# A change to a kernel

A Trainium2 kernel in raw Bass for eight cores. Each change is traced through the code before it is run; then its result is given, and at the end why.

## The inputs

From the reference program:

~~~python
D_MODEL = 1024
BATCH = 8
SEQ = 4096
DEPTH = 4
POOL_WIDTH = D_MODEL // 2
POOL_WINDOWS = (2, 4, 8, 16)
N_POOL_GROUPS = 4
POOL_GROUP = POOL_WIDTH // N_POOL_GROUPS
POOL_MAX_WINDOW = 16
CONV_WIDTH = D_MODEL // 2
CONV_KERNEL = 31
LRU_WIDTH = D_MODEL
LRU_HEADS = 4
LRU_BLOCK = LRU_WIDTH // LRU_HEADS
LRU_CONV = 4
LRU_C = 8.0
N_BRANCHES = 3
IN_WIDTH = 2 * POOL_WIDTH + 3 * CONV_WIDTH + 2 * LRU_WIDTH + N_BRANCHES * D_MODEL
EPS = 1e-6
kernel_name = "hybrid_pool_conv_rglru_gated_trunk"
def setup_inputs(seed: int = 0) -> dict:
    key = jax.random.key(seed)
    ks = jax.random.split(key, 24)
    f32 = jnp.float32
    def nrm(k, shape, fan_in):
        return jax.random.normal(k, shape, f32) * (fan_in ** -0.5)
    def small(k, shape, s=0.01):
        return jax.random.normal(k, shape, f32) * s
    a0 = jax.random.uniform(ks[17], (DEPTH, LRU_WIDTH), f32, 0.9, 0.999)
    sig = a0 ** (1.0 / LRU_C)
    lru_lambda = jnp.log(sig) - jnp.log1p(-sig)
    return {
        "x": jax.random.normal(ks[0], (BATCH, SEQ, D_MODEL), f32),
        "norm_pre": 1.0 + small(ks[1], (DEPTH, D_MODEL), 0.05),
        "w_in": nrm(ks[2], (DEPTH, D_MODEL, IN_WIDTH), D_MODEL),
        "pool_w": nrm(ks[3], (DEPTH, N_POOL_GROUPS, POOL_GROUP, POOL_GROUP), POOL_GROUP),
        "pool_scale": 1.0 + small(ks[4], (DEPTH, POOL_WIDTH), 0.05),
        "w_pool_out": nrm(ks[5], (DEPTH, POOL_WIDTH, D_MODEL), POOL_WIDTH),
        "conv_dw": nrm(ks[6], (DEPTH, CONV_KERNEL, CONV_WIDTH), CONV_KERNEL),
        "conv_b": small(ks[7], (DEPTH, CONV_WIDTH)),
        "conv_ln_g": 1.0 + small(ks[8], (DEPTH, CONV_WIDTH), 0.05),
        "conv_ln_b": small(ks[9], (DEPTH, CONV_WIDTH)),
        "w_conv_out": nrm(ks[10], (DEPTH, CONV_WIDTH, D_MODEL), CONV_WIDTH),
        "lru_conv_w": nrm(ks[11], (DEPTH, LRU_CONV, LRU_WIDTH), LRU_CONV),
        "lru_conv_b": small(ks[12], (DEPTH, LRU_WIDTH)),
        "lru_wa": nrm(ks[13], (DEPTH, LRU_HEADS, LRU_BLOCK, LRU_BLOCK), LRU_BLOCK),
        "lru_ba": small(ks[14], (DEPTH, LRU_WIDTH)),
        "lru_wx": nrm(ks[15], (DEPTH, LRU_HEADS, LRU_BLOCK, LRU_BLOCK), LRU_BLOCK),
        "lru_bx": small(ks[16], (DEPTH, LRU_WIDTH)),
        "lru_lambda": lru_lambda,
        "w_lru_out": nrm(ks[18], (DEPTH, LRU_WIDTH, D_MODEL), LRU_WIDTH),
        "w_out": nrm(ks[19], (DEPTH, D_MODEL, D_MODEL), D_MODEL),
        "norm_post": 1.0 + small(ks[20], (DEPTH, D_MODEL), 0.05),
    }
~~~

## The kernel

This version passes the check below. Parts that the changes do not touch are left out, as marked.

~~~python
import numpy as np
import concourse.bass as bass
import concourse.mybir as mybir
from concourse.bass_utils import run_bass_kernel_spmd
F32 = mybir.dt.float32
F32R = mybir.dt.float32r
BF16 = mybir.dt.bfloat16
AF = mybir.ActivationFunctionType
ALU = mybir.AluOpType
D = 1024
SEQ = 4096
DEPTH = 4
T = 512
NKT = 8
INW = 7680
EPS = 1e-6
NVL = 132
NCONST = 1952
NPH = 4
NG = 16
NSH = 9
HIST = 8
CH = 4096
RING = 5
NSQ = 5
NBF = 6
NCF = 2
NPK = 23
PK_USED = [CH] * 15 + [512, CH, CH, CH, CH, CH, CH, CH]
NSC = 27
SC_USED = PK_USED + [CH] * 4
SETS = {AF.Silu: (1,), AF.Tanh: (1, 2), AF.Exp: (3, 2), AF.Ln: (3,)}
class Op:
    __slots__ = ("eng", "fn", "deps", "order", "sig", "val", "dma_key", "uid", "cost", "lat", "table",
                 "succ", "left", "ready", "due")
    def __init__(self, eng, fn, dma_key=None, uid=0, cost=0.3, lat=0.0, table=()):
        self.eng = eng
        self.fn = fn
# ... lines 39 to 44 left out
        self.cost = cost
        self.lat = lat
        self.table = table
        self.succ = []
        self.left = 0
        self.ready = 0.0
        self.due = 1e18
class Prog:
    ENGS = ("pe", "act", "dve", "pool", "sp")
# ... lines 54 to 59 left out
    def _dep(self, op, prod, raw):
# ... lines 61 to 67 left out
        if prod not in op.deps:
            op.deps.append(prod)
    def add(self, eng, fn, reads=(), writes=(), dma_key=None, cost=0.3, lat=0.0, table=()):
        self.n += 1
        op = Op(eng, fn, dma_key, self.n, cost, lat, table)
        for k in reads:
            b = self.bufs.setdefault(k, {"w": [], "r": []})
            for w in b["w"]:
                self._dep(op, w, True)
        for k in writes:
            b = self.bufs.setdefault(k, {"w": [], "r": []})
            for w in b["w"]:
                self._dep(op, w, False)
            for r in b["r"]:
                self._dep(op, r, False)
        for k in reads:
            self.bufs[k]["r"].append(op)
        for k in writes:
            b = self.bufs[k]
            b["w"] = [op]
            b["r"] = []
        self.all.append(op)
        return op
    def arrange(self):
# ... lines 92 to 107 left out
        wait = {e: [] for e in self.ENGS}
        table = 0
        dma_free = 0.0
        for o in self.all:
            if o.left == 0:
                wait[o.eng].append(o)
        done = 0
        self.span = 0.0
        while done < len(self.all):
            best, at = None, 1e18
            for e in self.ENGS:
                if wait[e]:
                    x = max(free[e], min(o.ready for o in wait[e]))
                    if x < at:
                        best, at = e, x
            assert best is not None, "no order"
            ready = [o for o in wait[best] if o.ready <= at + 1e-9]
            if best == "act":
                o = min(ready, key=lambda o: (o.due + (6.0 if o.table and table not in o.table else 0.0), o.uid))
# ... lines 127 to 143 left out
            for s in o.succ:
                s.ready = max(s.ready, at + cost if s.eng == best == "pe" else end + (0.15 if s.eng != best else 0.07))
                s.left -= 1
                if s.left == 0:
                    wait[s.eng].append(s)
    def emit(self, nc, sems, final_waits):
        for e in self.ENGS:
# ... lines 151 to 158 left out
        engs = {"pe": "tensor", "act": "scalar", "dve": "vector", "pool": "gpsimd", "sp": "sync"}
        def run(ename):
            def body(eng):
                waited = {}
                for op in self.ops[ename]:
                    need = {}
                    for d in op.deps:
                        key = d.dma_key if d.dma_key is not None else d.eng
                        need[key] = max(need.get(key, 0), d.val)
                    for key, val in need.items():
                        if waited.get(key, 0) >= val:
                            continue
                        eng.wait_ge(sems[key], val)
                        waited[key] = val
                    ins = op.fn(eng)
                    if op.dma_key is not None:
                        ins.then_inc(sems[op.dma_key], 16)
                    elif op.sig:
                        ins.then_inc(sems[ename], 1)
                if ename == "sp":
                    for key in final_waits:
                        if key in self.dma_cnt:
                            eng.wait_ge(sems[key], self.dma_cnt[key])
            return body
        with nc.Block() as block:
# ... lines 184 to 186 left out
def build_nc(n_tiles=SEQ // T, depth=DEPTH, debug=False):
    ntok = n_tiles * T
    nc = bass.Bass("TRN2", target_bir_lowering=False, dynamic_dma_scratch_size=1024)
    xT = nc.dram_tensor("xT", [NKT, 128, ntok], F32, kind="ExternalInput").ap()
    wpk = nc.dram_tensor("wpk", [depth, NPK, 128, CH], F32, kind="ExternalInput").ap()
    vecs_d = nc.dram_tensor("vecs", [128, DEPTH * NVL], F32, kind="ExternalInput").ap()
    cst_d = nc.dram_tensor("cst", [128, NCONST], F32, kind="ExternalInput").ap()
    oT = nc.dram_tensor("oT", [NKT, 128, ntok], F32, kind="ExternalOutput").ap()
    wsc = nc.dram_tensor("wsc", [depth, NSC, 128, CH], BF16, kind="Internal").ap()
    xsc = nc.dram_tensor("xsc", [NKT, 128, ntok], F32, kind="Internal").ap()
    P = Prog()
    import contextlib
    es = contextlib.ExitStack()
    with es:
        def sb(name, shape, dt):
            return es.enter_context(nc.sbuf_tensor(name, shape, dt))
        X = sb("X", [128, 2, NKT, T], F32)
        H = sb("H", [128, 2, NKT, T], BF16)
        UP = sb("UP", [128, 4, T], BF16)
        UC = sb("UC", [128, 4, T], BF16)
        UL = sb("UL", [128, 8, T], BF16)
        MB = sb("MB", [128, 8, T], BF16)
        M = sb("M", [128, 8, T], F32)
        RSTD = sb("RSTD", [128, 2, T], F32)
        PTOKS = sb("PTOKS", [128, T], BF16)
        HST = sb("HST", [128, 8], F32)
        C = sb("C", [128, 4, NPH, 128], BF16)
        CP = sb("CP", [128, NG, HIST + 128], BF16)
        SIL = MB[:, 0:4, :].rearrange("p f (g n) -> p f g n", g=4)
        M8 = sb("M8", [128, NG, NPH, 32], BF16)
        TAP = sb("TAP", [128, NG * NSH * NPH], BF16)
        EB = sb("EB", [128, 32], BF16)
        BONES = sb("BONES", [128, 128], F32R)
        R = sb("R", [128, 8, T + 4], BF16)
        FP = sb("FP", [128, 12, T], F32)
        FS = sb("FS", [128, 2, T], F32)
        PT = sb("PT", [128, 4, T], BF16)
        BP = sb("BP", [128, NBF, T], BF16)
        RNG = sb("RNG", [128, RING, CH], BF16)
        VEC = sb("VEC", [128, DEPTH * NVL], F32)
        DV = sb("DV", [128, DEPTH * 40], F32)
        TMPV = sb("TMPV", [128, 4 * 32], F32)
        ONES = sb("ONES", [128, 128], F32R)
        EPSD = sb("EPSD", [128, 4], F32)
        SQ = sb("SQ", [128, NSQ, T], F32R)
        LNA = sb("LNA", [128, 4, T], F32R)
        CF = sb("CF", [128, NCF, T], F32)
        BAND = sb("BAND", [128, 12, 128], BF16)
        PS = es.enter_context(nc.psum_tensor("PS", [128, 8, T], F32))
        dma_keys = (["xi0", "xi1", "xo0", "xo1", "vec", "cst", "cst1", "cst3", "tap", "cn", "pw"] + [f"xf{i}" for i in range(NKT)] + [f"xl{i}" for i in range(NKT)] + [f"cp{i}" for i in range(4)] + [f"wb{i}" for i in range(RING)]
                    + [f"ring{i}" for i in range(RING)] + [f"rc{i}" for i in range(RING)] + [f"wc{i}" for i in range(4)])
        sems = {k: es.enter_context(nc.semaphore(k)) for k in ["pe", "act", "dve", "pool", "sp"] + dma_keys}
        rot = {"b": 0, "p": 0, "c": 0, "q": 0, "wc": 0}
        def turn(kind, n):
            i = rot[kind] % n
            rot[kind] += 1
            return i
        def btile():
            i = turn("b", NBF)
            return BP[:, i, :], f"BP{i}"
        def qtile():
            i = turn("q", NSQ)
            return SQ[:, i, :], f"SQ{i}"
        def pbank():
            i = turn("p", 7)
            return PS[:, i, :], f"PS{i}"
        def mm(out, lhsT, rhs, start, stop, reads, writes, n=512):
            return P.add("pe", lambda e: e.matmul(out, lhsT, rhs, start=start, stop=stop), reads, writes,
                         cost=0.0025 + n * 0.00042, lat=0.2)
        def act(out, in_, func, reads, writes, bias=None, scale=None, n=512):
            kw = {}
            if bias is not None:
                kw["bias"] = bias
            if scale is not None:
                kw["scale"] = scale
            return P.add("act", lambda e: e.activation(out, in_, func, **kw), reads, writes,
                         cost=0.06 + n * 0.00086, lat=0.2, table=SETS.get(func, ()))
        def vcost(eng, n):
            return 0.1 + n * 0.0011 if eng == "dve" else 0.2 + n * 0.0021
        def tt(eng, out, in0, in1, op, reads, writes, n=512):
            return P.add(eng, lambda e: e.tensor_tensor(out, in0, in1, op), reads, writes, cost=vcost(eng, n), lat=0.1)
        def ts(eng, out, in0, s1, op0, reads, writes, s2=None, op1=None, n=512):
            if op1 is None:
                return P.add(eng, lambda e: e.tensor_scalar(out, in0, s1, None, op0), reads, writes, cost=vcost(eng, n), lat=0.1)
            return P.add(eng, lambda e: e.tensor_scalar(out, in0, s1, s2, op0, op1), reads, writes, cost=vcost(eng, n), lat=0.1)
        def stt(out, in0, scalar, in1, op0, op1, reads, writes, n=512):
            return P.add("dve", lambda e: e.scalar_tensor_tensor(out, in0, scalar, in1, op0, op1), reads, writes,
                         cost=vcost("dve", n), lat=0.1)
        def cp(eng, out, in_, reads, writes, n=512):
            return P.add(eng, lambda e: e.tensor_copy(out, in_), reads, writes, cost=vcost(eng, n), lat=0.1)
        def dma(out, in_, key, reads, writes, eng="sp", mb=1.0):
            return P.add(eng, lambda e: e.dma_start(out=out, in_=in_), reads, writes, dma_key=key,
                         cost=1.0 if eng == "pool" else 0.1, lat=3.5 * mb)
        dma(VEC[:], vecs_d[:, :], "vec", [], ["VEC"], mb=0.4)
        dma(BAND[:].rearrange("p a b -> p (a b)"), cst_d[:, 256:1792], "cst1", [], ["BAND"], eng="pool", mb=0.5)
        dma(EB[:], cst_d[:, 1792:1824], "cst3", [], ["EB"], eng="pool", mb=0.1)
        P.add("dve", lambda e: e.memset(FS[:, 0, 0:128], 1.0), [], ["FS0"], cost=0.2)
        cp("dve", ONES[:], FS[:, 0, 0:128], ["FS0"], ["ONES"], n=128)
        P.add("dve", lambda e: e.memset(FS[:, 1, 0:128], 0.0), [], ["FS1"])
        for q in range(NPH):
            P.add("dve", lambda e, q=q: e.memset(FS[q * 32:(q + 1) * 32, 1, q * 32:(q + 1) * 32], 1.0), [], ["FS1"])
        cp("dve", BONES[:], FS[:, 1, 0:128], ["FS1"], ["BONES"], n=128)
        P.add("pool", lambda e: e.memset(EPSD[:, 0:1], float(D * EPS)), [], ["EPSD"])
# ... lines 290 to 292 left out
        EPSH = sb("EPSH", [128, 1], F32)
# ... lines 294 to 314 left out
        def taps(l):
            dma(TAP[:], wpk[l, 15, :, 512:512 + NG * NSH * NPH], "tap", [], ["TAP"], eng="pool", mb=0.3)
        def last_shift(l):
            tt("dve", M8[:].rearrange("p g q f -> p (g q) f"), EB[:].unsqueeze(1).broadcast_to([128, 64, 32]),
               TAP[:, 512:576].unsqueeze(2).broadcast_to([128, 64, 32]), ALU.mult, ["EB", "TAP"], ["M8"], n=2048)
        nslot = [0]
        def next_chunk(l, t, c):
# ... lines 322 to 343 left out
            return RNG[:, s, :], key
        def fold(l):
            wt, wtk = RNG[:, nslot[0] % RING, :], f"RNG{nslot[0] % RING}"
            dma(wt, wpk[l, 0], f"rc{nslot[0] % RING}", [], [wtk], eng="pool", mb=2)
            nslot[0] += 1
            s = nslot[0] % RING
            out, ok = RNG[:, s, :], f"RNG{s}"
            nslot[0] += 1
            pw, pwk = btile()
            dma(pw, wpk[l, 15, :, 0:512], "pw", [], [pwk], eng="pool", mb=0.3)
            for kt in range(NKT):
                ps, pk = pbank()
                for g in range(4):
                    mm(ps[:, g * 128:(g + 1) * 128], wt[:, g * 1024 + kt * 128:g * 1024 + (kt + 1) * 128], pw[:, g * 128:(g + 1) * 128],
                       True, True, [wtk, pwk], [pk], n=128)
                act(out[:, kt * 512:(kt + 1) * 512], ps, AF.Copy, [pk], [ok])
            dma(wsc[l, 0], out, f"wb{s}", [ok], [f"WSC{l}_0"])
            return out, ok
        def cast_weights(l, c, when):
            used = SC_USED[c]
            q = turn("wc", 4)
            dma(wsc[l, c, :, 0:used], wpk[l, c, :, 0:used], f"wc{q}", [when], [f"WSC{l}_{c}", f"WCQ{q}"], eng="pool",
                mb=3 * used / 4096.0)
        SUMB = (PS[:, 7, :], "PS7")
        class NormSum:
            def __init__(self):
                self.n = 0
                self.tiles = []
                self.ready = []
            def add(self, src, reads):
                a, k = qtile()
                act(a, src, AF.Square, reads, [k])
                self.tiles.append((a, k))
                self.n += 1
                if self.n % 2 == 0:
                    self.join(self.n // 2 - 1, 2)
                if self.n % 4 == 0:
                    self.ready.append(self.tiles.pop())
            def join(self, i, n):
                (a, ak), (b, bk) = self.tiles[-2:]
                tt("pool", b, a.bitcast(F32), b.bitcast(F32), ALU.add, [ak, bk], [bk])
                self.tiles.pop(-2)
                if self.n % 4 == 0:
                    (a, ak), (b, bk) = self.tiles[-2:]
                    tt("pool", b, a.bitcast(F32), b.bitcast(F32), ALU.add, [ak, bk], [bk])
                    self.tiles.pop(-2)
            def step(self, i):
                a, k = self.ready[i]
                mm(SUMB[0], ONES[:], a, i == 0, i == NKT // 4 - 1, ["ONES", k], [SUMB[1]])
        def colsum(tiles, ones, onek):
            ps, pk = pbank()
            for i, (a, k) in enumerate(tiles):
                mm(ps, ones[:], a, i == 0, i == len(tiles) - 1, [onek, k], [pk])
            return ps, pk
        def rsqrt_of(out, ok, ps, pk, eps):
            act(out, ps, AF.Ln, [pk, "EPSD"], [ok], bias=eps)
            act(out, out, AF.Exp, [ok], [ok], scale=-0.5)
        def proj(w, wk, ncol, src, srck, nk=NKT):
            ps, pk = pbank()
            for kt in range(nk):
                mm(ps, w[:, kt, ncol:ncol + 128], src[:, kt, :], kt == 0, kt == nk - 1, [srck(kt), wk], [pk])
            return ps, pk
        class Tile:
            def __init__(self, l, t):
# ... lines 408 to 413 left out
                self.Hs = H[:, self.par]
            def vcol(self, off, i=0):
                return VEC[:, self.vb + off + i:self.vb + off + i + 1]
            def dcol(self, off, i=0):
                return DV[:, self.db + off + i:self.db + off + i + 1]
            def xk(self, i):
                return f"X{self.par}_{i}"
            def hk(self, i):
                return f"H{self.par}_{i}"
            def chunk(self, c, nk=NKT):
                w, wk = next_chunk(self.l, self.t, c)
                return w[:, 0:nk * (SC_USED[c] // nk)].rearrange("p (k f) -> p k f", k=nk), wk
            def hproj(self, w, wk, ncol):
                return proj(w, wk, ncol, self.Hs, self.hk)
            def load(self):
                src = xT if self.l == 0 else xsc
                if self.l == self.t == 0:
                    for k in range(NKT):
                        dma(self.Xs[:, k, :], src[k, :, self.tok], f"xf{k}", [], [self.xk(k)], mb=0.25)
                    return
                dma(self.Xs, src[:, :, self.tok].rearrange("k p t -> p k t"), f"xi{self.par}",
                    [f"XD{self.t}"], [self.xk(k) for k in range(NKT)], mb=2)
            def front(self):
                ns = NormSum()
                for kt in range(NKT):
                    ns.add(self.Xs[:, kt, :], [self.xk(kt)])
                yield
                ns.step(0)
                yield
                ns.step(1)
                ps, pk = SUMB
                rs = RSTD[:, 0, :]
                rsqrt_of(rs, "RS0", ps, pk, EPSD[:, 0:1])
                for kt in range(NKT):
                    stt(self.Hs[:, kt, :], self.Xs[:, kt, :], self.dcol(0, kt), rs, ALU.mult, ALU.mult,
                        [self.xk(kt), f"DVh{self.l}", "RS0"], [self.hk(kt)])
            def glu(self):
                allcp = [f"CP{p}_{g}" for p in range(4) for g in range(4)]
                if self.t == 0:
                    P.add("pool", lambda e: e.memset(CP[:, :, 0:HIST], 0.0), [], allcp)
                else:
                    cp("pool", CP[:, :, 0:HIST], CP[:, :, 128:128 + HIST], allcp, allcp, n=NG * HIST)
                w2, k2 = self.chunk(2)
                w3, k3 = self.chunk(3)
                for ft in range(4):
                    psv, pkv = self.hproj(w2, k2, ft * 128)
                    psg, pkg = self.hproj(w3, k3, ft * 128)
                    f, fk = FS[:, ft % 2, :], f"FS{ft % 2}"
                    f3 = f.rearrange("p (q n) -> p q n", q=NPH)
                    act(f3, psg.rearrange("p (n q) -> p q n", q=NPH), AF.Tanh, [pkg], [fk], scale=0.5)
                    stt(C[:, ft], f3, 1.0, psv.rearrange("p (n q) -> p q n", q=NPH), ALU.add, ALU.mult, [pkv, fk], [f"C{ft}"])
                for g4 in range(4):
                    for p in range(NPH):
                        dma(CP[p * 32:(p + 1) * 32, g4:NG:4, HIST:HIST + 128], C[g4 * 32:(g4 + 1) * 32, :, p, :], f"cp{g4}",
                            [f"C{f}" for f in range(4)], [f"CP{p}_{g4}"], mb=0.03)
            def rval(self):
                if self.t == 0:
                    P.add("pool", lambda e: e.memset(R[:, :, 0:3], 0.0), [], [f"R{f}" for f in range(8)])
                    P.add("pool", lambda e: e.memset(HST[:], 0.0), [], [f"HST{f}" for f in range(8)])
                else:
                    cp("pool", R[:, :, 0:3], R[:, :, T:T + 3], [f"R{f}" for f in range(8)], [f"R{f}" for f in range(8)], n=24)
                for half in range(2):
                    w, wk = self.chunk(5 + half)
                    for f4 in range(4):
                        ft = half * 4 + f4
                        ps, pk = self.hproj(w, wk, f4 * 128)
                        act(R[:, ft, 3:3 + T], ps, AF.Copy, [pk], [f"R{ft}"])
                        yield
            def pval(self):
                w, wk = fold(0) if self.l == self.t == 0 else next_chunk(self.l, self.t, 0)
                w = w.rearrange("p (k f) -> p k f", k=NKT)
                if self.t > 0:
                    cp("pool", PTOKS[:], PT[:, 3, :], ["PT3"], ["PTOKS"])
                for t4 in range(4):
                    ps, pk = pbank()
                    for kt in range(NKT):
                        mm(ps, self.Hs[:, kt, t4 * 128:(t4 + 1) * 128], w[:, kt, :], kt == 0, kt == NKT - 1,
                           [self.hk(kt), wk], [pk])
                    act(PT[:, t4, :], ps, AF.Copy, [pk], [f"PT{t4}"])
            def gate(self, c, dst, name, base=0):
                w, wk = self.chunk(c)
                for f in range(4):
                    ps, pk = self.hproj(w, wk, f * 128)
                    act(dst[:, base + f, :], ps, AF.Silu, [pk], [f"{name}{base + f}"])
# ... lines 498 to 509 left out
            def conv(self, ft):
                w, wk0 = next_chunk(self.l, self.t, 23 + ft)
                ps, pk = pbank()
                for g4 in range(4):
                    g = ft * 4 + g4
                    for m in range(NSH):
                        wm, wk = (w[:, (g4 * 8 + m) * 128:(g4 * 8 + m + 1) * 128], wk0) if m < 8 else (
                            M8[:, g].rearrange("p q f -> p (q f)"), "M8")
                        mm(ps[:, g4 * 128:(g4 + 1) * 128], wm, CP[:, g, HIST - m:HIST - m + 128], m == 0, m == NSH - 1,
                           [f"CP{p}_{g4}" for p in range(4)] + [wk], [pk], n=128)
                cb = VEC[:, self.vb + 20 + ft * 4:self.vb + 24 + ft * 4].unsqueeze(2).broadcast_to([128, 4, 128])
                tt("dve", LNA[:, ft, :].rearrange("p (g n) -> p g n", g=4), ps.rearrange("p (g n) -> p g n", g=4), cb, ALU.add,
                   [pk, "VEC"], [f"LNA{ft}"])
            def lnorm(self):
                csq = []
                for ft in range(4):
                    a2, a2k = qtile()
                    act(a2, LNA[:, ft, :].bitcast(F32), AF.Square, [f"LNA{ft}"], [a2k])
                    csq.append((a2, a2k))
                psm, pkm = colsum([(LNA[:, ft, :], f"LNA{ft}") for ft in range(4)], BONES, "BONES")
                pss, pks = colsum(csq, BONES, "BONES")
                s1, s2 = FS[:, 0, 256:384], FS[:, 1, 256:384]
                for ps, pk, i, s in ((psm, pkm, 0, s1), (pss, pks, 1, s2)):
                    act(FS[:, i, 0:256], ps[:, 0:256], AF.Copy, [pk], [f"FS{i}"], n=256)
                    tt("dve", FS[:, i, 0:256], FS[:, i, 0:256], ps[:, 256:512], ALU.add, [pk, f"FS{i}"], [f"FS{i}"], n=256)
                    tt("dve", s, FS[:, i, 0:128], FS[:, i, 128:256], ALU.add, [f"FS{i}"], [f"FS{i}"], n=128)
                q = FS[:, 1, 384:512]
                tt("dve", q, s1, s1, ALU.mult, ["FS0"], ["FS1"], n=128)
                stt(s2, s2, 512.0, q, ALU.mult, ALU.subtract, ["FS1"], ["FS1"], n=128)
                act(s2, s2, AF.Ln, ["FS1", "EPSD"], ["FS1"], bias=EPSD[:, 1:2], scale=1.0 / (512.0 * 512.0), n=128)
                act(s2, s2, AF.Exp, ["FS1"], ["FS1"], scale=-0.5, n=128)
                for ft in range(4):
                    x = LNA[:, ft, :].bitcast(F32).rearrange("p (g n) -> p g n", g=4)
                    a, ak = M[:, 4 + ft, :].rearrange("p (g n) -> p g n", g=4), f"M{4 + ft}"
                    stt(a, s1.unsqueeze(1).broadcast_to([128, 4, 128]), -1.0 / 512.0, x, ALU.mult, ALU.add,
                        [f"LNA{ft}", "FS0"], [ak])
                    tt("dve", a, a, s2.unsqueeze(1).broadcast_to([128, 4, 128]), ALU.mult, [ak, "FS1"], [ak])
                    for g4 in range(4):
                        g = ft * 4 + g4
                        act(SIL[:, ft, g4, :], a[:, g4, :], AF.Silu, [ak, "VEC"] + ([f"MB{ft}"] if g4 else []),
                            [f"SIL{g}"] + ([] if g4 else [f"MB{ft}"]), bias=self.vcol(52, g), scale=self.vcol(36, g), n=128)
                for g4 in range(4):
                    for q in range(NPH):
                        dma(C[g4 * 32:(g4 + 1) * 32, :, q, :], SIL[q * 32:(q + 1) * 32, :, g4, :], "cn",
                            [f"SIL{f * 4 + g4}" for f in range(4)] + [f"MB{f}" for f in range(4)], [f"CN{q}_{g4}"], mb=0.03)
                for ft in range(4):
                    tt("pool", UC[:, ft, :].rearrange("p (n q) -> p n q", q=NPH), C[:, ft].rearrange("p q n -> p n q"),
                       UC[:, ft, :].rearrange("p (n q) -> p n q", q=NPH), ALU.mult,
                       [f"CN{q}_{g4}" for q in range(4) for g4 in range(4)] + [f"C{ft}", f"UC{ft}"], [f"UC{ft}"])
            def lfp(self, hd, k):
                i = (hd % 2) * 6 + k
                return FP[:, i, :], f"FP{i}"
            def lru_weights(self):
                wax, self.waxk = next_chunk(self.l, self.t, 16)
                self.wav = wax[:, 0:2048].rearrange("p (h k f) -> p h k f", h=4, k=2)
                self.wxv = wax[:, 2048:4096].rearrange("p (h k f) -> p h k f", h=4, k=2)
            def lru_conv(self, hd):
                xcb = []
                for f2 in range(2):
                    ft = hd * 2 + f2
                    a, ak = self.lfp(hd, f2)
                    for k in range(4):
                        wk = self.vcol(100 + ft * 4 + k)
                        if k == 0:
                            ts("dve", a, R[:, ft, 0:T], wk, ALU.mult, [f"R{ft}", "VEC"], [ak], s2=self.vcol(68, ft), op1=ALU.add)
                        else:
                            stt(a, R[:, ft, k:k + T], wk, a, ALU.mult, ALU.add, [f"R{ft}", "VEC", ak], [ak])
                    b, bk = btile()
                    act(b, a, AF.Copy, [ak], [bk])
                    xcb.append((b, bk))
                self.xcb[hd] = xcb
            def lru_gates(self, hd):
                xcb = self.xcb[hd]
                for f2 in range(2):
                    ft = hd * 2 + f2
                    psr, pkr = pbank()
                    for k2 in range(2):
                        mm(psr, self.wav[:, hd, k2, f2 * 128:(f2 + 1) * 128], xcb[k2][0], k2 == 0, k2 == 1,
                           [xcb[k2][1], self.waxk], [pkr])
                    psi, pki = pbank()
                    for k2 in range(2):
                        mm(psi, self.wxv[:, hd, k2, f2 * 128:(f2 + 1) * 128], xcb[k2][0], k2 == 0, k2 == 1,
                           [xcb[k2][1], self.waxk], [pki])
                    rg, rgk = self.lfp(hd, 2 + f2)
                    ig, igk = self.lfp(hd, 4 + f2)
                    act(rg, psr, AF.Tanh, [pkr, f"DVl{self.l}"], [rgk], bias=self.dcol(24, ft), scale=0.5)
                    act(ig, psi, AF.Tanh, [pki, f"DVl{self.l}"], [igk], bias=self.dcol(32, ft), scale=0.5)
            def lru_scan(self, hd):
                for f2 in range(2):
                    ft = hd * 2 + f2
                    xc, xck = self.lfp(hd, f2)
                    av, avk = self.lfp(hd, 2 + f2)
                    ig, igk = self.lfp(hd, 4 + f2)
                    act(av, av, AF.Exp, [avk, f"DVl{self.l}"], [avk], scale=self.dcol(16, ft), bias=self.dcol(16, ft))
                    stt(xc, ig, 1.0, xc, ALU.add, ALU.mult, [igk, xck], [xck])
                    stt(ig, av, float(1.0 - 2.0 ** -24), av, ALU.min, ALU.mult, [avk], [igk])
                    act(ig, ig, AF.Ln, [igk, "EPSD"], [igk], bias=EPSD[:, 2:3], scale=-1.0)
                    act(ig, ig, AF.Exp, [igk, "EPSH"], [igk], bias=EPSH[:], scale=0.5)
                    tt("dve", xc, xc, ig, ALU.mult, [xck, igk], [xck])
                    P.add("dve", lambda e, av=av, xc=xc, ig=ig, ini=HST[:, ft:ft + 1]: e.tensor_tensor_scan(
                        ig, av, xc, ini, ALU.mult, ALU.add), [avk, xck, f"HST{ft}"], [igk], cost=1.3, lat=0.1)
                    cp("pool", HST[:, ft:ft + 1], ig[:, T - 1:T], [igk], [f"HST{ft}"], n=1)
                    tt("pool", UL[:, ft, :], ig, UL[:, ft, :], ALU.mult, [igk, f"UL{ft}"], [f"UL{ft}"])
            def merge(self, bi):
                wy, wg, U, nk, uname = [(17, (9, 10), UP, 4, "UP"), (18, (11, 12), UC, 4, "UC"),
                                        ((19, 20), (13, 14), UL, 8, "UL")][bi]
                for half in range(2):
                    g, gk = self.chunk(wg[half])
                    if bi < 2 and half == 0:
                        y, yk = self.chunk(wy, nk)
                    if bi == 2:
                        y, yk = self.chunk(wy[half], nk)
                    for j4 in range(4):
                        j = half * 4 + j4
                        psg, pkg = self.hproj(g, gk, j4 * 128)
                        psy, pky = proj(y, yk, j4 * 128 if bi == 2 else j * 128, U, lambda kt: f"{uname}{kt}", nk)
                        ci = turn("c", NCF)
                        f, fk = CF[:, ci, :], f"CF{ci}"
                        act(f, psg, AF.Tanh, [pkg], [fk], scale=0.5)
                        if bi == 0:
                            stt(M[:, j, :], f, 1.0, psy, ALU.add, ALU.mult, [pky, fk], [f"M{j}"])
                        else:
                            stt(f, f, 1.0, psy, ALU.add, ALU.mult, [pky, fk], [fk])
                            if bi == 1:
                                tt("pool", M[:, j, :], M[:, j, :], f, ALU.add, [f"M{j}", fk], [f"M{j}"])
                            else:
                                tt("pool", MB[:, j, :], M[:, j, :], f, ALU.add, [f"M{j}", fk], [f"MB{j}"])
                        yield
            def wout(self):
                ns = NormSum()
                for half in range(2):
                    w, wk = self.chunk(21 + half)
                    for j4 in range(4):
                        j = half * 4 + j4
                        ps, pk = proj(w, wk, j4 * 128, MB, lambda kt: f"MB{kt}")
                        act(M[:, j, :], ps, AF.Copy, [pk], [f"M{j}"])
                        ns.add(ps, [pk])
                        if j == 7:
                            ns.step(0)
                yield
                yield
                yield
                ns.step(1)
                rs = RSTD[:, 1, :]
                rsqrt_of(rs, "RS1", SUMB[0], SUMB[1], EPSD[:, 3:4])
                for j in range(NKT):
                    stt(M[:, j, :], M[:, j, :], self.dcol(8, j), rs, ALU.mult, ALU.mult, [f"M{j}", f"DVp{self.l}", "RS1"], [f"M{j}"])
                    tt("dve" if j % 2 == 0 else "pool", self.Xs[:, j, :], self.Xs[:, j, :], M[:, j, :], ALU.add,
                       [self.xk(j), f"M{j}"], [self.xk(j)])
                dst = oT if self.l == depth - 1 else xsc
                if self is seq[-1]:
                    for j in range(NKT):
                        dma(dst[j, :, self.tok], self.Xs[:, j, :], f"xl{j}", [self.xk(j)], [f"XL{j}"], mb=0.25)
                    return
                dma(dst[:, :, self.tok].rearrange("k p t -> p k t"), self.Xs, f"xo{self.par}",
                    [self.xk(k) for k in range(NKT)], [f"XD{self.t}"], mb=2)
        def run(steps):
            for _ in steps:
                pass
        seq = [Tile(l, t) for l in range(depth) for t in range(n_tiles)]
# ... lines 670 to 673 left out
        for n, cur in enumerate(seq):
            nxt = seq[n + 1] if n + 1 < len(seq) else None
            casts = []
            if cur.l + 1 < depth:
                casts = [c for c in range(1, NPK) if c != 15 and (2 + c % (n_tiles - 2) if cur.l == 0 else c % n_tiles) == cur.t]
            def some_casts(n, when):
                for c in casts[:n]:
                    cast_weights(cur.l + 1, c, when)
                del casts[:n]
            some_casts(1, cur.hk(0))
            if cur.t == min(1, n_tiles - 1) and cur.l + 1 < depth:
                taps(cur.l + 1)
            if cur.t == 0:
                last_shift(cur.l)
            if n:
                cur.glu()
            if cur.t == min(6, n_tiles - 1) and cur.l + 1 < depth:
                fold(cur.l + 1)
            tail = seq[n - 1].wout() if n else iter(())
            next(tail, None)
            for _ in cur.rval():
                next(tail, None)
            run(tail)
            if not n:
                cur.glu()
            cur.lru_conv(0)
            cur.lru_conv(1)
            if n:
                cur.conv(0)
            cur.pval()
            if not n:
                cur.conv(0)
            some_casts(1, "R7")
            cur.conv(1)
            cur.gate(7, UL, "UL", 0)
            cur.lru_weights()
            cur.lru_gates(0)
            cur.lru_scan(0)
            cur.gate(1, UP, "UP")
            cur.lru_gates(1)
            cur.lru_scan(1)
            cur.lru_conv(2)
            cur.lru_conv(3)
            cur.conv(2)
            cur.band()
            cur.gate(4, UC, "UC")
            cur.conv(3)
            cur.gate(8, UL, "UL", 4)
            some_casts(9, "C3")
            cur.lnorm()
            cur.lru_weights()
            cur.lru_gates(2)
            cur.lru_scan(2)
            if nxt is not None:
                nxt.load()
            for j, _ in enumerate(cur.merge(0)):
                if j == 3:
                    cur.lru_gates(3)
                    cur.lru_scan(3)
            fr = nxt.front() if nxt is not None else iter(())
            next(fr, None)
            for j, _ in enumerate(cur.merge(1)):
                if j >= 6:
                    next(fr, None)
            for j, _ in enumerate(cur.merge(2)):
                if j == 3:
                    run(fr)
        run(seq[-1].wout())
        P.arrange()
        P.emit(nc, sems, dma_keys)
    return nc
def _band_consts():
    cst = np.zeros((128, NCONST), np.float32)
    cst[:, 0:128] = np.eye(128, dtype=np.float32)
    cst[:, 128:256] = 1.0
# ... lines 749 to 760 left out
    cst[:, 1792:1824] = 0.5 * np.tile(np.eye(32, dtype=np.float32), (4, 1))
    cst[:, 1824:1952] = np.kron(np.eye(4), np.ones((32, 32)))
    return cst
def _pack(inputs, depth):
# ... lines 765 to 768 left out
    def kmaj(w):
        K, N = w.shape
# ... lines 771 to 773 left out
    for l in range(depth):
# ... lines 775 to 792 left out
        for off, name in ((20, "conv_b"), (36, "conv_ln_g"), (52, "conv_ln_b")):
            vecs[:, vb + off:vb + off + NG] = np.tile(f(name)[l].reshape(NG, 32).T, (NPH, 1))
# ... lines 795 to 801 left out
        tap = np.zeros((NPH, 32, NG, NSH * NPH), np.float32)
        for p in range(NPH):
            tap[p, :, :, p:p + 31] = lag
        tap = tap.reshape(128, NG, NSH * NPH)
        wpk[l, 15, :, 512:1024] = tap[:, :, 0:32].reshape(128, 512)
        wpk[l, 15, :, 1024:1088] = tap[:, :, 32:36].reshape(128, 64)
    return wpk, vecs
def run(inputs, n_tiles=SEQ // T, depth=DEPTH, n_cores=8, trace=False, debug=False):
    x = np.asarray(inputs["x"], dtype=np.float32)
    ntok = n_tiles * T
    wpk, vecs = _pack(inputs, depth)
    cst = _band_consts()
    nc = build_nc(n_tiles, depth, debug)
    in_maps = []
    for b in range(n_cores):
        xT = np.ascontiguousarray(x[b, :ntok, :].T).reshape(NKT, 128, ntok)
        in_maps.append({"xT": xT, "wpk": wpk, "vecs": vecs, "cst": cst})
    res = run_bass_kernel_spmd(nc, in_maps, core_ids=list(range(n_cores)), trace=trace)
    out = np.stack([r["oT"].reshape(D, ntok).T for r in res.results], axis=0)
    return out, res
def kernel(**inputs):
    out, _ = run(inputs)
    return np.ascontiguousarray(out.astype(np.float32))
~~~

## The check

Each version is built for the chip and then run in the instruction-level simulator with its race detector on. The run must end, and the outputs must be finite and agree with the reference within bounds. A version can fail by a data race, a semaphore race, a deadlock, NaN or inf, wrong values, a read of memory that it has not written, or a refusal by the build. The simulator fills memory that was never written with NaN and refuses most reads of bytes that still belong to an earlier tile.

## Change 1, to the kernel above

~~~diff
--- before.py
+++ after.py
@@ -193,6 +193,7 @@
     cst_d = nc.dram_tensor("cst", [128, NCONST], F32, kind="ExternalInput").ap()
     oT = nc.dram_tensor("oT", [NKT, 128, ntok], F32, kind="ExternalOutput").ap()
     wsc = nc.dram_tensor("wsc", [depth, NSC, 128, CH], BF16, kind="Internal").ap()
+    csc = nc.dram_tensor("csc", [2, 128, 4 * T], BF16, kind="Internal").ap()
     xsc = nc.dram_tensor("xsc", [NKT, 128, ntok], F32, kind="Internal").ap()
     P = Prog()
     import contextlib
@@ -233,7 +234,7 @@
         CF = sb("CF", [128, NCF, T], F32)
         BAND = sb("BAND", [128, 12, 128], BF16)
         PS = es.enter_context(nc.psum_tensor("PS", [128, 8, T], F32))
-        dma_keys = (["xi0", "xi1", "xo0", "xo1", "vec", "cst", "cst1", "cst3", "tap", "cn", "pw"] + [f"xf{i}" for i in range(NKT)] + [f"xl{i}" for i in range(NKT)] + [f"cp{i}" for i in range(4)] + [f"wb{i}" for i in range(RING)]
+        dma_keys = (["xi0", "xi1", "xo0", "xo1", "vec", "cst", "cst1", "cst3", "tap", "pw", "ci", "co"] + [f"cn{i}" for i in range(4)] + [f"xf{i}" for i in range(NKT)] + [f"xl{i}" for i in range(NKT)] + [f"cp{i}" for i in range(4)] + [f"wb{i}" for i in range(RING)]
                     + [f"ring{i}" for i in range(RING)] + [f"rc{i}" for i in range(RING)] + [f"wc{i}" for i in range(4)])
         sems = {k: es.enter_context(nc.semaphore(k)) for k in ["pe", "act", "dve", "pool", "sp"] + dma_keys}
         rot = {"b": 0, "p": 0, "c": 0, "q": 0, "wc": 0}
@@ -259,24 +260,27 @@
                 kw["bias"] = bias
             if scale is not None:
                 kw["scale"] = scale
+            ptrs = int(bias is not None and not isinstance(bias, float)) + int(scale is not None and not isinstance(scale, float))
             return P.add("act", lambda e: e.activation(out, in_, func, **kw), reads, writes,
-                         cost=0.06 + n * 0.00086, lat=0.2, table=SETS.get(func, ()))
-        def vcost(eng, n):
-            return 0.1 + n * 0.0011 if eng == "dve" else 0.2 + n * 0.0021
+                         cost=0.08 + n * 0.00086 + 0.1 * ptrs, lat=0.2, table=SETS.get(func, ()))
+        def vcost(eng, n, reads):
+            if eng == "pool":
+                return 0.2 + n * 0.0025
+            return 0.1 + n * (0.00115 if any(r.startswith("PS") for r in reads) else 0.0014)
         def tt(eng, out, in0, in1, op, reads, writes, n=512):
-            return P.add(eng, lambda e: e.tensor_tensor(out, in0, in1, op), reads, writes, cost=vcost(eng, n), lat=0.1)
+            return P.add(eng, lambda e: e.tensor_tensor(out, in0, in1, op), reads, writes, cost=vcost(eng, n, reads), lat=0.1)
         def ts(eng, out, in0, s1, op0, reads, writes, s2=None, op1=None, n=512):
             if op1 is None:
-                return P.add(eng, lambda e: e.tensor_scalar(out, in0, s1, None, op0), reads, writes, cost=vcost(eng, n), lat=0.1)
-            return P.add(eng, lambda e: e.tensor_scalar(out, in0, s1, s2, op0, op1), reads, writes, cost=vcost(eng, n), lat=0.1)
+                return P.add(eng, lambda e: e.tensor_scalar(out, in0, s1, None, op0), reads, writes, cost=vcost(eng, n, reads), lat=0.1)
+            return P.add(eng, lambda e: e.tensor_scalar(out, in0, s1, s2, op0, op1), reads, writes, cost=vcost(eng, n, reads), lat=0.1)
         def stt(out, in0, scalar, in1, op0, op1, reads, writes, n=512):
             return P.add("dve", lambda e: e.scalar_tensor_tensor(out, in0, scalar, in1, op0, op1), reads, writes,
-                         cost=vcost("dve", n), lat=0.1)
+                         cost=vcost("dve", n, reads), lat=0.1)
         def cp(eng, out, in_, reads, writes, n=512):
-            return P.add(eng, lambda e: e.tensor_copy(out, in_), reads, writes, cost=vcost(eng, n), lat=0.1)
+            return P.add(eng, lambda e: e.tensor_copy(out, in_), reads, writes, cost=vcost(eng, n, reads), lat=0.1)
         def dma(out, in_, key, reads, writes, eng="sp", mb=1.0):
             return P.add(eng, lambda e: e.dma_start(out=out, in_=in_), reads, writes, dma_key=key,
-                         cost=1.0 if eng == "pool" else 0.1, lat=3.5 * mb)
+                         cost=1.0 if eng == "pool" else 0.5 if mb > 0.05 else 0.71, lat=3.0 * mb)
         dma(VEC[:], vecs_d[:, :], "vec", [], ["VEC"], mb=0.4)
         dma(BAND[:].rearrange("p a b -> p (a b)"), cst_d[:, 256:1792], "cst1", [], ["BAND"], eng="pool", mb=0.5)
         dma(EB[:], cst_d[:, 1792:1824], "cst3", [], ["EB"], eng="pool", mb=0.1)
@@ -367,29 +371,15 @@
         SUMB = (PS[:, 7, :], "PS7")
         class NormSum:
             def __init__(self):
-                self.n = 0
                 self.tiles = []
-                self.ready = []
             def add(self, src, reads):
                 a, k = qtile()
                 act(a, src, AF.Square, reads, [k])
                 self.tiles.append((a, k))
-                self.n += 1
-                if self.n % 2 == 0:
-                    self.join(self.n // 2 - 1, 2)
-                if self.n % 4 == 0:
-                    self.ready.append(self.tiles.pop())
-            def join(self, i, n):
-                (a, ak), (b, bk) = self.tiles[-2:]
-                tt("pool", b, a.bitcast(F32), b.bitcast(F32), ALU.add, [ak, bk], [bk])
-                self.tiles.pop(-2)
-                if self.n % 4 == 0:
-                    (a, ak), (b, bk) = self.tiles[-2:]
-                    tt("pool", b, a.bitcast(F32), b.bitcast(F32), ALU.add, [ak, bk], [bk])
-                    self.tiles.pop(-2)
             def step(self, i):
-                a, k = self.ready[i]
-                mm(SUMB[0], ONES[:], a, i == 0, i == NKT // 4 - 1, ["ONES", k], [SUMB[1]])
+                for k in range(4 * i, 4 * i + 4):
+                    a, key = self.tiles[k]
+                    mm(SUMB[0], ONES[:], a, k == 0, k == NKT - 1, ["ONES", key], [SUMB[1]])
         def colsum(tiles, ones, onek):
             ps, pk = pbank()
             for i, (a, k) in enumerate(tiles):
@@ -435,12 +425,11 @@
                     [f"XD{self.t}"], [self.xk(k) for k in range(NKT)], mb=2)
             def front(self):
                 ns = NormSum()
-                for kt in range(NKT):
-                    ns.add(self.Xs[:, kt, :], [self.xk(kt)])
-                yield
-                ns.step(0)
-                yield
-                ns.step(1)
+                for h in range(2):
+                    for kt in range(4 * h, 4 * h + 4):
+                        ns.add(self.Xs[:, kt, :], [self.xk(kt)])
+                    yield
+                    ns.step(h)
                 ps, pk = SUMB
                 rs = RSTD[:, 0, :]
                 rsqrt_of(rs, "RS0", ps, pk, EPSD[:, 0:1])
@@ -462,23 +451,23 @@
                     f3 = f.rearrange("p (q n) -> p q n", q=NPH)
                     act(f3, psg.rearrange("p (n q) -> p q n", q=NPH), AF.Tanh, [pkg], [fk], scale=0.5)
                     stt(C[:, ft], f3, 1.0, psv.rearrange("p (n q) -> p q n", q=NPH), ALU.add, ALU.mult, [pkv, fk], [f"C{ft}"])
-                for g4 in range(4):
-                    for p in range(NPH):
-                        dma(CP[p * 32:(p + 1) * 32, g4:NG:4, HIST:HIST + 128], C[g4 * 32:(g4 + 1) * 32, :, p, :], f"cp{g4}",
-                            [f"C{f}" for f in range(4)], [f"CP{p}_{g4}"], mb=0.03)
-            def rval(self):
+                dma(csc[0].rearrange("p (f q n) -> p f q n", f=4, q=NPH), C[:], "ci", [f"C{f}" for f in range(4)], ["CSC0"], mb=0.5)
+                rows = csc[0].rearrange("(g c) (f q n) -> q c f g n", g=4, f=4, q=NPH)
+                for p in range(NPH):
+                    dma(CP[p * 32:(p + 1) * 32, :, HIST:HIST + 128].rearrange("c (f g) n -> c f g n", f=4), rows[p], f"cp{p}", ["CSC0"],
+                        [f"CP{p}_{f}" for f in range(4)], mb=0.2)
+            def rval_start(self):
                 if self.t == 0:
                     P.add("pool", lambda e: e.memset(R[:, :, 0:3], 0.0), [], [f"R{f}" for f in range(8)])
                     P.add("pool", lambda e: e.memset(HST[:], 0.0), [], [f"HST{f}" for f in range(8)])
                 else:
                     cp("pool", R[:, :, 0:3], R[:, :, T:T + 3], [f"R{f}" for f in range(8)], [f"R{f}" for f in range(8)], n=24)
-                for half in range(2):
-                    w, wk = self.chunk(5 + half)
-                    for f4 in range(4):
-                        ft = half * 4 + f4
-                        ps, pk = self.hproj(w, wk, f4 * 128)
-                        act(R[:, ft, 3:3 + T], ps, AF.Copy, [pk], [f"R{ft}"])
-                        yield
+            def rval(self, half):
+                w, wk = self.chunk(5 + half)
+                for f4 in range(4):
+                    ft = half * 4 + f4
+                    ps, pk = self.hproj(w, wk, f4 * 128)
+                    act(R[:, ft, 3:3 + T], ps, AF.Copy, [pk], [f"R{ft}"])
             def pval(self):
                 w, wk = fold(0) if self.l == self.t == 0 else next_chunk(self.l, self.t, 0)
                 w = w.rearrange("p (k f) -> p k f", k=NKT)
@@ -516,7 +505,7 @@
                         wm, wk = (w[:, (g4 * 8 + m) * 128:(g4 * 8 + m + 1) * 128], wk0) if m < 8 else (
                             M8[:, g].rearrange("p q f -> p (q f)"), "M8")
                         mm(ps[:, g4 * 128:(g4 + 1) * 128], wm, CP[:, g, HIST - m:HIST - m + 128], m == 0, m == NSH - 1,
-                           [f"CP{p}_{g4}" for p in range(4)] + [wk], [pk], n=128)
+                           [f"CP{p}_{ft}" for p in range(4)] + [wk], [pk], n=128)
                 cb = VEC[:, self.vb + 20 + ft * 4:self.vb + 24 + ft * 4].unsqueeze(2).broadcast_to([128, 4, 128])
                 tt("dve", LNA[:, ft, :].rearrange("p (g n) -> p g n", g=4), ps.rearrange("p (g n) -> p g n", g=4), cb, ALU.add,
                    [pk, "VEC"], [f"LNA{ft}"])
@@ -548,14 +537,15 @@
                         g = ft * 4 + g4
                         act(SIL[:, ft, g4, :], a[:, g4, :], AF.Silu, [ak, "VEC"] + ([f"MB{ft}"] if g4 else []),
                             [f"SIL{g}"] + ([] if g4 else [f"MB{ft}"]), bias=self.vcol(52, g), scale=self.vcol(36, g), n=128)
+                dma(csc[1].rearrange("p (f g n) -> p f g n", f=4, g=4), SIL, "co",
+                    [f"SIL{g}" for g in range(NG)] + [f"MB{f}" for f in range(4)], ["CSC1"], mb=0.5)
+                rows = csc[1].rearrange("(q c) (f g n) -> g c f q n", q=NPH, f=4, g=4)
                 for g4 in range(4):
-                    for q in range(NPH):
-                        dma(C[g4 * 32:(g4 + 1) * 32, :, q, :], SIL[q * 32:(q + 1) * 32, :, g4, :], "cn",
-                            [f"SIL{f * 4 + g4}" for f in range(4)] + [f"MB{f}" for f in range(4)], [f"CN{q}_{g4}"], mb=0.03)
+                    dma(C[g4 * 32:(g4 + 1) * 32], rows[g4], f"cn{g4}", ["CSC1"], [f"CN{g4}"], mb=0.2)
                 for ft in range(4):
-                    tt("pool", UC[:, ft, :].rearrange("p (n q) -> p n q", q=NPH), C[:, ft].rearrange("p q n -> p n q"),
+                    tt("dve", UC[:, ft, :].rearrange("p (n q) -> p n q", q=NPH), C[:, ft].rearrange("p q n -> p n q"),
                        UC[:, ft, :].rearrange("p (n q) -> p n q", q=NPH), ALU.mult,
-                       [f"CN{q}_{g4}" for q in range(4) for g4 in range(4)] + [f"C{ft}", f"UC{ft}"], [f"UC{ft}"])
+                       [f"CN{g4}" for g4 in range(4)] + [f"C{ft}", f"UC{ft}"], [f"UC{ft}"])
             def lfp(self, hd, k):
                 i = (hd % 2) * 6 + k
                 return FP[:, i, :], f"FP{i}"
@@ -571,7 +561,8 @@
                     for k in range(4):
                         wk = self.vcol(100 + ft * 4 + k)
                         if k == 0:
-                            ts("dve", a, R[:, ft, 0:T], wk, ALU.mult, [f"R{ft}", "VEC"], [ak], s2=self.vcol(68, ft), op1=ALU.add)
+                            stt(a, R[:, ft, 0:T], wk, self.vcol(68, ft).broadcast_to([128, T]), ALU.mult, ALU.add,
+                                [f"R{ft}", "VEC"], [ak])
                         else:
                             stt(a, R[:, ft, k:k + T], wk, a, ALU.mult, ALU.add, [f"R{ft}", "VEC", ak], [ak])
                     b, bk = btile()
@@ -607,7 +598,7 @@
                     act(ig, ig, AF.Exp, [igk, "EPSH"], [igk], bias=EPSH[:], scale=0.5)
                     tt("dve", xc, xc, ig, ALU.mult, [xck, igk], [xck])
                     P.add("dve", lambda e, av=av, xc=xc, ig=ig, ini=HST[:, ft:ft + 1]: e.tensor_tensor_scan(
-                        ig, av, xc, ini, ALU.mult, ALU.add), [avk, xck, f"HST{ft}"], [igk], cost=1.3, lat=0.1)
+                        ig, av, xc, ini, ALU.mult, ALU.add), [avk, xck, f"HST{ft}"], [igk], cost=1.5, lat=0.1)
                     cp("pool", HST[:, ft:ft + 1], ig[:, T - 1:T], [igk], [f"HST{ft}"], n=1)
                     tt("pool", UL[:, ft, :], ig, UL[:, ft, :], ALU.mult, [igk, f"UL{ft}"], [f"UL{ft}"])
             def merge(self, bi):
@@ -643,11 +634,9 @@
                         j = half * 4 + j4
                         ps, pk = proj(w, wk, j4 * 128, MB, lambda kt: f"MB{kt}")
                         act(M[:, j, :], ps, AF.Copy, [pk], [f"M{j}"])
+                        if j == 4:
+                            ns.step(0)
                         ns.add(ps, [pk])
-                        if j == 7:
-                            ns.step(0)
-                yield
-                yield
                 yield
                 ns.step(1)
                 rs = RSTD[:, 1, :]
@@ -685,58 +674,52 @@
                 taps(cur.l + 1)
             if cur.t == 0:
                 last_shift(cur.l)
-            if n:
-                cur.glu()
-            if cur.t == min(6, n_tiles - 1) and cur.l + 1 < depth:
-                fold(cur.l + 1)
-            tail = seq[n - 1].wout() if n else iter(())
-            next(tail, None)
-            for _ in cur.rval():
-                next(tail, None)
-            run(tail)
-            if not n:
-                cur.glu()
+            cur.rval_start()
+            cur.rval(0)
             cur.lru_conv(0)
             cur.lru_conv(1)
-            if n:
-                cur.conv(0)
-            cur.pval()
-            if not n:
-                cur.conv(0)
-            some_casts(1, "R7")
-            cur.conv(1)
+            cur.glu()
+            cur.rval(1)
             cur.gate(7, UL, "UL", 0)
             cur.lru_weights()
             cur.lru_gates(0)
             cur.lru_scan(0)
+            cur.lru_conv(2)
+            tail = seq[n - 1].wout() if n else iter(())
+            next(tail, None)
+            cur.lru_gates(1)
+            run(tail)
+            cur.lru_scan(1)
+            cur.lru_conv(3)
+            cur.conv(0)
+            cur.pval()
+            some_casts(1, "R7")
+            cur.conv(1)
+            if cur.t == min(6, n_tiles - 1) and cur.l + 1 < depth:
+                fold(cur.l + 1)
+            cur.conv(2)
             cur.gate(1, UP, "UP")
-            cur.lru_gates(1)
-            cur.lru_scan(1)
-            cur.lru_conv(2)
-            cur.lru_conv(3)
-            cur.conv(2)
+            cur.conv(3)
+            cur.gate(4, UC, "UC")
+            cur.lnorm()
             cur.band()
-            cur.gate(4, UC, "UC")
-            cur.conv(3)
             cur.gate(8, UL, "UL", 4)
-            some_casts(9, "C3")
-            cur.lnorm()
+            some_casts(9, "LNA3")
             cur.lru_weights()
             cur.lru_gates(2)
             cur.lru_scan(2)
+            cur.lru_gates(3)
+            cur.lru_scan(3)
             if nxt is not None:
                 nxt.load()
-            for j, _ in enumerate(cur.merge(0)):
-                if j == 3:
-                    cur.lru_gates(3)
-                    cur.lru_scan(3)
+            run(cur.merge(0))
             fr = nxt.front() if nxt is not None else iter(())
             next(fr, None)
             for j, _ in enumerate(cur.merge(1)):
-                if j >= 6:
+                if j == 6:
                     next(fr, None)
             for j, _ in enumerate(cur.merge(2)):
-                if j == 3:
+                if j == 1:
                     run(fr)
         run(seq[-1].wout())
         P.arrange()
~~~

### Trace

**Step 1. The diff in order.**
- New DRAM `csc` [2,128,2048] bf16.
- `dma_keys`: "cn" becomes `cn0..cn3`; "ci" and "co" are added.
- Cost formulas change; `vcost` takes `reads`.
- `NormSum`: the Pool adds go; all eight squares enter PS7 directly.
- `front`: two halves of four squares.
- `glu`: 16 SBUF copies become one store to `csc[0]` and four loads to CP; `rval` is split.
- `conv`: reads `CP{p}_{ft}`.
- `lnorm`: the return goes through `csc[1]`; the UC product moves to DVE.
- `lru_conv`: the first op becomes `stt` with a broadcast bias.
- `wout`: `step(0)` at j == 4, one yield.
- Main loop: new order.

**Step 2. Do eight squares fit in five SQ slots?** In `front` the first resume adds squares 0..3, say in slots 0,1,2,3. The second resume runs `step(0)`, reading those four, and then adds 4..7 in slots 4,0,1,2. The overwrites of 0,1,2 are added after the matmuls that read them, so the `k in writes` loop gives them WAR edges. `step(1)` reads 4,0,1,2. `qtile` is otherwise called only in `lnorm` and `wout`, neither of which lies between the resumes. In `wout`, j = 0..3 add four, j == 4 runs `step(0)` before `ns.add`, and j = 4..7 add the rest. Between its yield and `run(tail)` stands only `lru_gates(1)`, with no `qtile`. At most four are live.

**Step 3. PS7.** `mm(SUMB[0], ..., k == 0, k == NKT - 1` starts once and stops once over k = 0..7. Could front and wout groups interleave? `front` of the next tile finishes at merge(2) j == 1, and its Ln reads PS7. The `wout` that follows writes PS7 with a WAR edge on that read. `pbank` turns over banks 0..6 only. The Trainium skill's PSUM page says that a second start clears the bits of an open group in the bank; here no second group is open. SQ tiles are F32R written by ACT Square, the same form that `lnorm` feeds to `colsum`.

**Step 4. `glu` addressing.** C is [128,4,4,128], so `csc[0]` row p column is f·512+q·128+n. `rows[p]` has shape (c 32, f 4, g 4, n 128) and reads row g·32+c at f·512+p·128+n, which is C[g·32+c, f, p, n]. The destination's middle axis of 16 splits as f·4+g. The old form wrote `CP[..., g4:NG:4]`, which is index g4+4f: equal. For p=0,f=0,g=0 it is CP[0:32,0]; for p=3,f=3,g=3 it is CP[96:128,15] from C[96:128,3,3]. Each operand has at most four dims and a contiguous last one; the SBUF side takes its partitions from dim 0 alone. No printed line bounds DMA dims below four.

**Step 5. CP keys.** Each load writes `CP{p}_{f}` for all f. `conv(ft)` reads groups 4ft..4ft+3 under `CP{p}_{ft}` for four p, so it waits on all four loads. The history copy uses `allcp` and is added before the loads; it reads 128:136 before they overwrite it. Tile 0 takes the memset of 0:8.

**Step 6. DRAM ordering.** "ci" writes `CSC0`; the loads read `CSC0` and thus wait for ci's full 16. The next tile's "ci" writes CSC0 and has WAR edges on cp0..cp3. The DMA page warns that a shared queue gives no order, but here every order is a semaphore wait. DVE's next write of `C{ft}` waits on "ci", and the next "ci" depends on that write, so the increments cannot mix. Each cp semaphore has one DMA per tile; the next has WAR edges on PE's reads.

**Step 7. `lnorm` return.** `csc[1]` row q·32+c holds f·512+g·128+n. `rows[g4]` yields (c,f,q,n), so C[g4·32+c,f,q,n] = SIL[q·32+c,f,g4,n], as before. Does anything order this write of C against the "ci" read, given that it names only `CN{g4}`? SP itself waited on ci before issuing the CP loads. Further, cn waits co, co waits SIL, SIL needs LNA, LNA needs conv, and conv needs CP. The order is carried. The previous tile's UC reads of C precede this tile's `stt` into `C{ft}` through the `C{ft}` read key. SIL aliases MB0..3, and "co" reads both key sets, so merge(2)'s MB writes wait.

**Step 8. UC on DVE.** All operands are bf16 SBUF from partition 0; the in-place UC uses one access pattern on both sides. The readers `CN0..3` cover the whole of C. `self.vcol(68, ft).broadcast_to([128, T])` is [128,1] spread to [128,512], fp32 SBUF from partition 0, with VEC in `reads`. It gives R·w+b, equal to the old two-op scalar form.

**Step 9. R, FP and BP after the reorder.** `rval_start` copies the history before either half. rval(0) writes R0..3, and lru_conv(0),(1) read R0..3; rval(1) precedes lru_conv(2), which reads R4,R5. lru_conv(2) reuses FP0,FP1 after scan(0); lru_conv(3) reuses FP6,FP7 after scan(1). BP: convs 0,1,2 take slots 0..5; conv 3 takes 0,1 after gates(0) read them. Then `fold` takes slot 2 (in `pval` at the first tile, or at t = 6), whose last reader gates(1) is already added. Live are 4,5,0,1, with two free. Would `band`, now between conv(3) and gates(2), take too many? The lines of `band` are left out, so nothing is assumed. It stood between lru_conv(2),(3) and gates(2) before too; the printed addition is one slot from `fold`, which fits by itself.

**Step 10. Weight ring.** `next_chunk` is partly left out. On the printed allocation of one slot per call, chunk 16 stays live through gates(1) with wout's 21 and 22 between: two further slots of five. Later gates(2),(3) directly follow their own `lru_weights`. merge holds y across g1, two away. Fold takes two slots and returns the second at once in `pval`.

**Step 11. M, MB, X, UL, casts.** wout(n-1) finishes before `conv(0)`, hence before `lnorm` writes M4..7 and MB, and before `nxt.load()` reuses that X parity. UL0..3 are gated before scans 0 and 1; UL4..7 before scans 2 and 3. UC is gated before `lnorm`, and UP before `band`. `LNA3` exists when `some_casts(9, "LNA3")` is added. All three front resumes occur (before merge(1), j == 6, merge(2) j == 1). `ptrs` and `vcost` receive defined arguments at the printed calls.

**Step 12. Hang?** `arrange` places operations only once their predecessors are placed (`s.left == 0`), so SP's new store and load order is a topological one. The new edges all point backward in program order.

**Step 13. Weighing.** No fault follows from the printed lines. The riskiest new access is cn's write into C under foreign keys; the chain from `CSC1` back through SIL, LNA and `CP{p}_{ft}` to "ci" closes it. What remains is the unprinted `band` and its BP use, and the four-dim DMA shapes. The forecast is a pass.

Verdict before the run: it passes the check (chance of passing: 79 in 100).

### Result

The version passed the check.

## Why change 1 passed

A near version failed with a semaphore race:

~~~text
SemaphoreRace: PE (I-274) waits for semaphore $137 cp0 >= 16, which can be met by SP (I-59048) (incremented it to 16) and also by SP (I-59060) (incremented it to 64): on hardware the wait may pass after either.
~~~

From that version to this one:

~~~diff
--- before.py
+++ after.py
@@ -455,7 +455,6 @@
                 rows = csc[0].rearrange("(g c) (f q n) -> q c f g n", g=4, f=4, q=NPH)
                 for p in range(NPH):
-                    for f in range(4):
-                        dma(CP[p * 32:(p + 1) * 32, f * 4:(f + 1) * 4, HIST:HIST + 128], rows[p, :, f], f"cp{p}", ["CSC0"],
-                            [f"CP{p}_{f}"], mb=0.1)
+                    dma(CP[p * 32:(p + 1) * 32, :, HIST:HIST + 128].rearrange("c (f g) n -> c f g n", f=4), rows[p], f"cp{p}", ["CSC0"],
+                        [f"CP{p}_{f}" for f in range(4)], mb=0.2)
             def rval_start(self):
                 if self.t == 0:
~~~

The near version broke on the `cp{p}` count. The rule, from the skill's DMA page, is that two in-flight DMAs sharing one semaphore can fill each other's count: an intermediate value does not say which transfer landed.

In the near version four loads, f = 0..3, increment one `cp{p}`, each writing only `CP{p}_{f}`. `conv(0)` reads `[f"CP{p}_{ft}" for p in range(4)]`, so PE waits for the first load alone, `cp0 >= 16`. The message says that increments taking cp0 to 16 and to 64 can both meet the wait; 64 is 4 x 16. The two SP instructions are likely the first and last of the p = 0 loads.

This version issues one load per p, writing `[f"CP{p}_{f}" for f in range(4)]`. Any of the four keys then leads to the tile's only increment on that semaphore. The next tile's load waits, through Pool's write of `allcp` at the start of `glu`, for PE's reads of the same keys, and those follow PE's wait, so it cannot supply the count early.

The earlier kernel also put four copies on each `cp{g4}`. There, each `conv` read all four `CP{p}_{g4}`, so the wait was for the tile's full 64.

Likely harm on a chip for the near version: PE reads CP before the load lands. Not run.

The trace in hindsight. The forecast was right. Step 6 decided it: "Each cp semaphore has one DMA per tile; the next has WAR edges on PE's reads." Step 5 gives the matching keys. Step 6's edge is loosely put: Pool's memset or history copy writes `allcp` before the loads and clears the recorded reads, so that Pool write has the WAR edges on PE's reads and the next load follows the Pool write. The order holds all the same.

Step 10 is false in "merge holds y across g1, two away": for bi < 2 the printed calls are g, y, g, so g1 is one call after y. The ring conclusion stands.

Step 9's doubt about `band` and BP, step 10's reliance on `next_chunk`, and step 4's doubt about four-dim DMA shapes are settled for this check by the pass. Step 12 rested on the partly left-out `arrange`.

To carry over. When DMA copies are regrouped or their reader's keys change, compare for each semaphore the value the reader waits for with all increments that can be in flight. A wait on part of a group sharing one semaphore is unsafe, even if each buffer key has its own edge, when another increment of the group is ordered neither after the wait nor after the increments that the wait counts.
